# Rescheduling the retention branch and the second attention block across PE, ACT and DVE, with new PSUM bank assignments

A Trainium2 kernel in raw Bass, reviewed for correctness before it was run.

## The reference

~~~python
import math
import jax, jax.numpy as jnp
from jax import lax
import numpy as np
D_MODEL = 1024
BATCH = 1
SEQ = 256
DEPTH = 2
CHUNK = 64
Q_BLOCK = 128
EPS = 1e-6
DA_HEADS = 4
DA_HEAD_DIM = 32
DA_V_DIM = 2 * DA_HEAD_DIM
DA_WIDTH = DA_HEADS * DA_V_DIM
DA_QK = DA_HEADS * 2 * DA_HEAD_DIM
SSM_HEADS = 8
SSM_HEAD_DIM = 64
SSM_WIDTH = SSM_HEADS * SSM_HEAD_DIM
SSM_STATE = 64
SSM_GROUPS = 2
SSM_CONV = 4
SSM_CONV_CH = SSM_WIDTH + 2 * SSM_GROUPS * SSM_STATE
RET_HEADS = 4
RET_KEY_DIM = 64
RET_V_DIM = 64
RET_WIDTH = RET_HEADS * RET_V_DIM
RET_QK = RET_HEADS * RET_KEY_DIM
ROPE_BASE = 10000.0
MIX_WIDTH = DA_WIDTH + SSM_WIDTH + RET_WIDTH
IN_SIZES = (DA_QK, DA_QK, DA_WIDTH,
            SSM_WIDTH, SSM_CONV_CH, SSM_HEADS,
            RET_QK, RET_QK, RET_WIDTH, RET_WIDTH)
IN_TOTAL = sum(IN_SIZES)
REL_BUCKETS = 32
REL_MAX_DIST = 128
FFN_DENSE = 2752
N_EXPERTS = 8
TOP_K = 2
FFN_EXPERT = 3584
N_DENSE_LAYERS = (DEPTH + 1) // 2
N_MOE_LAYERS = DEPTH // 2
kernel_name = "hybrid_diffattn_ssd_retention_moe"
def _split_points():
    pts, acc = [], 0
    for n in IN_SIZES[:-1]:
        acc += n
        pts.append(acc)
    return pts
def rmsnorm(x, g):
    xf = x.astype(jnp.float32)
    y = xf * lax.rsqrt(jnp.mean(xf * xf, axis=-1, keepdims=True) + EPS)
    return (y * g.astype(jnp.float32)).astype(x.dtype)
def t5_bucket(rel):
    half = REL_BUCKETS // 2
    max_exact = half // 2
    ret = jnp.where(rel > 0, half, 0)
    n = jnp.abs(rel)
    nf = jnp.maximum(n, 1).astype(jnp.float32)
    large = max_exact + (jnp.log(nf / max_exact) / math.log(REL_MAX_DIST / max_exact)
                         * (half - max_exact)).astype(jnp.int32)
    large = jnp.minimum(large, half - 1)
    return ret + jnp.where(n < max_exact, n, large)
def rotary(u):
    s, dh = u.shape[1], u.shape[-1]
    inv = 1.0 / (ROPE_BASE ** (jnp.arange(0, dh, 2, dtype=jnp.float32) / dh))
    ang = jnp.arange(s, dtype=jnp.float32)[:, None] * inv[None, :]
    cos = jnp.cos(ang)[None, :, None, :]
    sin = jnp.sin(ang)[None, :, None, :]
    u1, u2 = u[..., : dh // 2], u[..., dh // 2:]
    return jnp.concatenate([u1 * cos - u2 * sin, u1 * sin + u2 * cos], axis=-1).astype(u.dtype)
def diff_attention(q, k, v, lam, lam_init, rel_table, head_gain):
    b, s = q.shape[:2]
    nblk = s // Q_BLOCK
    scale = DA_HEAD_DIM ** -0.5
    k_pos = jnp.arange(s)
    qb = q.reshape(b, nblk, Q_BLOCK, DA_HEADS, 2, DA_HEAD_DIM).transpose(1, 0, 2, 3, 4, 5)
    def block(args):
        q_blk, i = args
        q_pos = i * Q_BLOCK + jnp.arange(Q_BLOCK)
        bias = rel_table[t5_bucket(k_pos[None, :] - q_pos[:, None])]
        bias = bias.astype(jnp.float32).transpose(2, 0, 1)
        allowed = (k_pos[None, :] // CHUNK) <= (q_pos[:, None] // CHUNK)
        logits = jnp.einsum('bqhtd,bkhtd->bhtqk', q_blk, k).astype(jnp.float32) * scale
        logits = jnp.where(allowed, logits + bias[None, :, None], -jnp.inf)
        p = jax.nn.softmax(logits, axis=-1)
        attn = p[:, :, 0] - lam * p[:, :, 1]
        return jnp.einsum('bhqk,bkhe->bqhe', attn.astype(v.dtype), v)
    out = lax.map(block, (qb, jnp.arange(nblk)))
    out = out.transpose(1, 0, 2, 3, 4).reshape(b, s, DA_HEADS, DA_V_DIM)
    out = rmsnorm(out, head_gain) * (1.0 - lam_init)
    return out.reshape(b, s, DA_WIDTH)
def causal_dwconv(u, w, bias):
    c = u.shape[-1]
    y = lax.conv_general_dilated(u, w[:, None, :].astype(u.dtype), window_strides=(1,),
                                 padding=[(SSM_CONV - 1, 0)],
                                 dimension_numbers=('NWC', 'WIO', 'NWC'),
                                 feature_group_count=c)
    return y + bias
def ssd_mixer(z, xbc_raw, dt_raw, conv_w, conv_b, dt_bias, a_log, d_skip, norm_g):
    b, s, _ = z.shape
    nc = s // CHUNK
    rep = SSM_HEADS // SSM_GROUPS
    xbc = jax.nn.silu(causal_dwconv(xbc_raw, conv_w, conv_b))
    xs, bm, cm = jnp.split(xbc, [SSM_WIDTH, SSM_WIDTH + SSM_GROUPS * SSM_STATE], axis=-1)
    xs = xs.reshape(b, nc, CHUNK, SSM_HEADS, SSM_HEAD_DIM)
    bm = jnp.repeat(bm.reshape(b, nc, CHUNK, SSM_GROUPS, SSM_STATE), rep, axis=3)
    cm = jnp.repeat(cm.reshape(b, nc, CHUNK, SSM_GROUPS, SSM_STATE), rep, axis=3)
    dt = jax.nn.softplus(dt_raw.astype(jnp.float32) + dt_bias)
    a = (-jnp.exp(a_log) * dt).reshape(b, nc, CHUNK, SSM_HEADS).transpose(0, 3, 1, 2)
    a_cs = jnp.cumsum(a, axis=-1)
    xdt = xs * dt.reshape(b, nc, CHUNK, SSM_HEADS)[..., None]
    causal = jnp.tril(jnp.ones((CHUNK, CHUNK), dtype=bool))
    seg = a_cs[..., :, None] - a_cs[..., None, :]
    lmat = jnp.exp(jnp.where(causal, seg, -jnp.inf))
    cb = jnp.einsum('bclhn,bcshn->bhcls', cm, bm) * lmat
    y_diag = jnp.einsum('bhcls,bcshp->bclhp', cb, xdt)
    decay_states = jnp.exp(a_cs[..., -1:] - a_cs)
    states = jnp.einsum('bclhn,bhcl,bclhp->bchpn', bm, decay_states, xdt)
    chunk_decay = jnp.exp(a_cs[..., -1])
    def step(h, inp):
        st, dec = inp
        return h * dec[..., None, None] + st, h
    h0 = jnp.zeros((b, SSM_HEADS, SSM_HEAD_DIM, SSM_STATE), states.dtype)
    _, prev = lax.scan(step, h0, (states.transpose(1, 0, 2, 3, 4), chunk_decay.transpose(2, 0, 1)))
    prev = prev.transpose(1, 0, 2, 3, 4)
    y_off = jnp.einsum('bclhn,bchpn,bhcl->bclhp', cm, prev, jnp.exp(a_cs))
    y = (y_diag + y_off + xs * d_skip[:, None]).reshape(b, s, SSM_WIDTH)
    y = (y * jax.nn.silu(z)).reshape(b, s, SSM_GROUPS, SSM_WIDTH // SSM_GROUPS)
    y = rmsnorm(y, norm_g.reshape(SSM_GROUPS, SSM_WIDTH // SSM_GROUPS))
    return y.reshape(b, s, SSM_WIDTH)
def retention(q, k, v, g, head_gain):
    b, s, _ = q.shape
    nc = s // CHUNK
    q = rotary(q.reshape(b, s, RET_HEADS, RET_KEY_DIM))
    k = rotary(k.reshape(b, s, RET_HEADS, RET_KEY_DIM)) * (RET_KEY_DIM ** -0.5)
    v = v.reshape(b, nc, CHUNK, RET_HEADS, RET_V_DIM)
    q = q.reshape(b, nc, CHUNK, RET_HEADS, RET_KEY_DIM)
    k = k.reshape(b, nc, CHUNK, RET_HEADS, RET_KEY_DIM)
    log_gamma = jnp.log1p(-jnp.power(2.0, -5.0 - jnp.arange(RET_HEADS, dtype=jnp.float32)))
    idx = jnp.arange(CHUNK, dtype=jnp.float32)
    intra_decay = jnp.exp(log_gamma[:, None, None] * jnp.abs(idx[:, None] - idx[None, :]))
    scores = jnp.einsum('bclhd,bcshd->bhcls', q, k) * intra_decay[:, None]
    o_intra = jnp.einsum('bhcls,bcshe->bclhe', scores, v)
    key_decay = jnp.exp(log_gamma[:, None] * (CHUNK - 1 - idx)[None, :])
    kv = jnp.einsum('bcshd,hs,bcshe->bchde', k, key_decay, v)
    chunk_decay = jnp.exp(log_gamma * CHUNK)
    def step(state, kv_c):
        return state * chunk_decay[:, None, None] + kv_c, state
    s0 = jnp.zeros((b, RET_HEADS, RET_KEY_DIM, RET_V_DIM), kv.dtype)
    _, prev = lax.scan(step, s0, kv.transpose(1, 0, 2, 3, 4))
    prev = prev.transpose(1, 0, 2, 3, 4)
    query_decay = jnp.exp(log_gamma[:, None] * (idx + 1.0)[None, :])
    o_cross = jnp.einsum('bclhd,bchde,hl->bclhe', q, prev, query_decay)
    o = (o_intra + o_cross).reshape(b, s, RET_HEADS, RET_V_DIM)
    o = rmsnorm(o, head_gain).reshape(b, s, RET_WIDTH)
    return jax.nn.silu(g) * o
def swiglu(h, w_gate, w_up, w_down):
    return (jax.nn.silu(h @ w_gate) * (h @ w_up)) @ w_down
def moe_swiglu(h, router_w, e_gate, e_up, e_down):
    b, s, d = h.shape
    t = h.reshape(b * s, d)
    logits = (t @ router_w).astype(jnp.float32)
    top_val, top_idx = lax.top_k(logits, TOP_K)
    gates = jax.nn.softmax(top_val, axis=-1)
    combine = jnp.sum(jax.nn.one_hot(top_idx, N_EXPERTS, dtype=jnp.float32) * gates[..., None], axis=1)
    out = jnp.zeros_like(t)
    for e in range(N_EXPERTS):
        y = swiglu(t, e_gate[e], e_up[e], e_down[e])
        out = out + combine[:, e:e + 1].astype(t.dtype) * y
    return out.reshape(b, s, d)
def setup_inputs(seed: int = 0) -> dict:
    key = jax.random.key(seed)
    ks = jax.random.split(key, 32)
    f32 = jnp.float32
    nrm = lambda k, shape, sc: jax.random.normal(k, shape, f32) * sc
    gain = lambda k, shape: 1.0 + 0.02 * jax.random.normal(k, shape, f32)
    dt0 = jnp.exp(jax.random.uniform(ks[13], (DEPTH, SSM_HEADS), f32, math.log(1e-3), math.log(1e-1)))
    return {
        "x": nrm(ks[0], (BATCH, SEQ, D_MODEL), 1.0),
        "w_in": nrm(ks[1], (DEPTH, D_MODEL, IN_TOTAL), D_MODEL ** -0.5),
        "w_out": nrm(ks[2], (DEPTH, MIX_WIDTH, D_MODEL), MIX_WIDTH ** -0.5),
        "attn_norm": gain(ks[3], (DEPTH, D_MODEL)),
        "ffn_norm": gain(ks[4], (DEPTH, D_MODEL)),
        "final_norm": gain(ks[5], (D_MODEL,)),
        "rel_bias": nrm(ks[6], (REL_BUCKETS, DA_HEADS), 0.3),
        "lambda_q1": nrm(ks[7], (DEPTH, DA_HEAD_DIM), 0.1),
        "lambda_k1": nrm(ks[8], (DEPTH, DA_HEAD_DIM), 0.1),
        "lambda_q2": nrm(ks[9], (DEPTH, DA_HEAD_DIM), 0.1),
        "lambda_k2": nrm(ks[10], (DEPTH, DA_HEAD_DIM), 0.1),
        "da_head_norm": gain(ks[11], (DEPTH, DA_V_DIM)),
        "conv_w": nrm(ks[12], (DEPTH, SSM_CONV, SSM_CONV_CH), SSM_CONV ** -0.5),
        "conv_b": nrm(ks[14], (DEPTH, SSM_CONV_CH), 0.02),
        "dt_bias": dt0 + jnp.log(-jnp.expm1(-dt0)),
        "a_log": jnp.log(jax.random.uniform(ks[15], (DEPTH, SSM_HEADS), f32, 1.0, 16.0)),
        "d_skip": 1.0 + 0.1 * jax.random.normal(ks[16], (DEPTH, SSM_HEADS), f32),
        "ssm_norm": gain(ks[17], (DEPTH, SSM_WIDTH)),
        "ret_head_norm": gain(ks[18], (DEPTH, RET_V_DIM)),
        "w_gate": nrm(ks[19], (N_DENSE_LAYERS, D_MODEL, FFN_DENSE), D_MODEL ** -0.5),
        "w_up": nrm(ks[20], (N_DENSE_LAYERS, D_MODEL, FFN_DENSE), D_MODEL ** -0.5),
        "w_down": nrm(ks[21], (N_DENSE_LAYERS, FFN_DENSE, D_MODEL), FFN_DENSE ** -0.5),
        "router_w": nrm(ks[22], (N_MOE_LAYERS, D_MODEL, N_EXPERTS), D_MODEL ** -0.5),
        "e_gate": nrm(ks[23], (N_MOE_LAYERS, N_EXPERTS, D_MODEL, FFN_EXPERT), D_MODEL ** -0.5),
        "e_up": nrm(ks[24], (N_MOE_LAYERS, N_EXPERTS, D_MODEL, FFN_EXPERT), D_MODEL ** -0.5),
        "e_down": nrm(ks[25], (N_MOE_LAYERS, N_EXPERTS, FFN_EXPERT, D_MODEL), FFN_EXPERT ** -0.5),
    }
def reference(x, w_in, w_out, attn_norm, ffn_norm, final_norm, rel_bias,
              lambda_q1, lambda_k1, lambda_q2, lambda_k2, da_head_norm,
              conv_w, conv_b, dt_bias, a_log, d_skip, ssm_norm, ret_head_norm,
              w_gate, w_up, w_down, router_w, e_gate, e_up, e_down):
    b, s, _ = x.shape
    split_pts = _split_points()
    for layer in range(DEPTH):
        h = rmsnorm(x, attn_norm[layer])
        proj = h @ w_in[layer]
        (da_q, da_k, da_v, ssm_z, ssm_xbc, ssm_dt,
         ret_q, ret_k, ret_v, ret_g) = jnp.split(proj, split_pts, axis=-1)
        lam_init = 0.8 - 0.6 * math.exp(-0.3 * layer)
        lam = (jnp.exp(jnp.sum(lambda_q1[layer] * lambda_k1[layer]).astype(jnp.float32))
               - jnp.exp(jnp.sum(lambda_q2[layer] * lambda_k2[layer]).astype(jnp.float32)) + lam_init)
        out_a = diff_attention(da_q.reshape(b, s, DA_HEADS, 2, DA_HEAD_DIM),
                               da_k.reshape(b, s, DA_HEADS, 2, DA_HEAD_DIM),
                               da_v.reshape(b, s, DA_HEADS, DA_V_DIM),
                               lam, lam_init, rel_bias, da_head_norm[layer])
        out_b = ssd_mixer(ssm_z, ssm_xbc, ssm_dt, conv_w[layer], conv_b[layer], dt_bias[layer],
                          a_log[layer], d_skip[layer], ssm_norm[layer])
        out_c = retention(ret_q, ret_k, ret_v, ret_g, ret_head_norm[layer])
        mix = jnp.concatenate([out_a.astype(x.dtype), out_b.astype(x.dtype), out_c.astype(x.dtype)], axis=-1)
        x = x + mix @ w_out[layer]
        h = rmsnorm(x, ffn_norm[layer])
        if layer % 2 == 0:
            i = layer // 2
            x = x + swiglu(h, w_gate[i], w_up[i], w_down[i])
        else:
            i = layer // 2
            x = x + moe_swiglu(h, router_w[i], e_gate[i], e_up[i], e_down[i])
    return rmsnorm(x, final_norm)
_drawn_inputs = setup_inputs
def setup_inputs(seed=0):
    import zlib
    import numpy as np
    out = dict(_drawn_inputs(seed))
    spreads = {}
    factors = {'final_norm': 7.312,
     'lambda_k2': 12.552,
     'ret_head_norm': 4.657,
     'ffn_norm': 3.086,
     'lambda_q1': 3.01,
     'lambda_k1': 3.033,
     'da_head_norm': 7.601,
     'conv_b': 2.722,
     'ssm_norm': 3.908}
    for name, (base, spread) in spreads.items():
        noise = np.random.default_rng([zlib.crc32(name.encode()), seed]).standard_normal(out[name].shape)
        drawn = base * np.exp(spread * noise) if base else spread * noise
        out[name] = __import__('jax').numpy.asarray(drawn.astype(out[name].dtype))
    for name, factor in factors.items():
        out[name] = (out[name] * factor).astype(out[name].dtype)
    return out
~~~

## The kernel before

This version passed the check below.

Parts that the change does not touch are left out, as marked.

~~~python
import math
from contextlib import ExitStack
import numpy as np
import concourse.bass as bass
from concourse import mybir
from concourse.alu_op_type import AluOpType as ALU
F32 = mybir.dt.float32
F32R = mybir.dt.float32r
I32 = mybir.dt.int32
U32 = mybir.dt.uint32
ACT = mybir.ActivationFunctionType
AX = mybir.AxisListType
P = 128
D = 1024
S = 256
TB = S // P
KC = D // P
DEPTH = 2
EPS = 1e-6
CHUNK = 64
DA_H, DA_D = 4, 32
SSM_H, SSM_G, SSM_N, SSM_P = 8, 2, 64, 64
HG = SSM_H // SSM_G
SSM_W = SSM_H * SSM_P
CONV = 4
CONV_CH = SSM_W + 2 * SSM_G * SSM_N
CC = CONV_CH // P
RET_H, RET_D = 4, 64
IN_TOTAL = 3 * 256 + SSM_W + CONV_CH + SSM_H + 4 * 256
BUCKETS = 32
FFN = 2752
NE = 8
FE = 3584
DA_OFF, SSM_OFF, RET_OFF = 0, 256, 768
UW = 2048
NST, NSP = 6, 3
KH = KC // 2
TW = 512
C_Z = 768
C_XBC = C_Z + SSM_W
C_DT = C_XBC + CONV_CH
C_RQ = C_DT + SSM_H
RANGES = [(C_XBC, 512, 512), (C_XBC + 512, 264, 256), (0, 512, 512), (C_RQ, 512, 0), (512, 512, 0),
          (C_RQ + 512, 512, 0), (1024, 256, 0)]
NR = len(RANGES)
R_XS, R_BCD, R_QK, R_RQK, R_VZ, R_RVG, R_Z = range(NR)
OUT_PAIRS = (3, 0, 1, 2)
CONV_PARTS = range(0, 4), range(4, 6)
DENSE = [(f, min(TW, FFN - f)) for f in range(0, FFN, TW)]
ND = len(DENSE)
ET = FE // TW
ROWS = dict(dt_bias=(0, 8), a_log=(8, 8), d_skip=(16, 8), ret=(24, 64), da=(88, 64), lam=(152, 128), ssm=(280, 512))
ROW_W = 792
SKEW = 512
# ... lines 55 to 103 left out
EU = expert_units()
NEU = len(EU)
assert NEU % NST == 0 and NEU % NSP == 0
HEAD = 2
# ... lines 108 to 118 left out
UNITS = plan()
U0 = len(UNITS)
FIRST = {u: i for i, u in enumerate(UNITS)}
def trunk(nc, a):
    ctx = ExitStack()
    with ctx:
        def sb(name, shape, dt=F32, stack=ctx):
            return stack.enter_context(nc.sbuf_tensor(name, shape, dt))
        def sem(name):
            return ctx.enter_context(nc.semaphore(name))
# ... lines 129 to 205 left out
        ps = ctx.enter_context(nc.psum_tensor("ps", [P, 8, 512], F32))
        skew = nc.dram_tensor("skew_scratch", (DA_H, P + 1, SKEW), F32, kind="Internal").ap()
# ... lines 208 to 255 left out
        def logits(tb):
            w = P * (tb + 1)
            flat = xn.rearrange("p b d -> p (b d)") if tb else big[:, 0:8 * w]
            return flat.rearrange("p (i k) -> p i k", i=8)
        def map_t(tb):
            return big[:, 0:8 * P] if tb else score_t[:, 6 * P:10 * P]
        def after(kind, layer, t, half=1):
# ... lines 263 to 265 left out
        COMB = (2, 3, 6, 7)
        ALL_ROWS = [(b, 4 + b) for b in range(4)]
        RET_ROWS, DA_ROWS, SSM_ROWS = [(3, 4)], [(0, 5)], [(1, 6), (2, 7)]
# ... lines 269 to 315 left out
        def _(pool):
# ... lines 317 to 321 left out
            pool.dma_start(conv_par.rearrange("p l c w -> p (l c w)"), a["p_conv"]).then_inc(s["par_in"], 16)
            pool.dma_start(ret_w.rearrange("p h c -> p (h c)"), a["c_ret"]).then_inc(s["par_in"], 16)
            pool.dma_start(score_t[:, 0:384], a["c_mask"]).then_inc(s["par_in"], 16)
            pool.wait_ge(s["bias_copied"], 1)
            pool.dma_start(skew[:, 0:P, :].rearrange("h p w -> p h w"), big.rearrange("p (h w) -> p h w", h=DA_H)) \
# ... lines 327 to 338 left out
        def _(act):
            act.dma_start(const[:], a["c_const"]).then_inc(s["const_in"], 16)
            act.dma_start(gains.rearrange("p n k -> p (n k)"), a["p_gains"]).then_inc(s["const_in"], 16)
            nxt = [0]
            def split_hi(n=1):
                for _ in range(n):
                    u = nxt[0]
# ... lines 346 to 352 left out
                    nc.scalar.activation(w_hi[p0:p0 + np_, u % NSP, 0:cols], stage[p0:p0 + np_, u % NST, 0:cols],
                                         ACT.Copy).then_inc(hi_done, 1)
            def copy(out, in_):
                return nc.scalar.activation(out, in_, ACT.Copy)
            def norm_roots(m):
# ... lines 358 to 369 left out
            def transposed_hi(first, pairs, gain):
                for i, (b, bank) in enumerate(pairs):
# ... lines 372 to 376 left out
                    last.then_inc(s["hi_t"], 1)
            def evict(layer, r):
                pair = 2 * (r % 2)
                act.wait_ge(used, after("in", layer, r))
# ... lines 381 to 392 left out
                else:
# ... lines 394 to 396 left out
                    last = copy(dst[:, 1, :], ps[:, pair + 1, 0:w])
                last.then_inc(s["evicted"], 1)
            def ssd_tap(c, part):
                act.wait_ge(s["evicted"], NR * c + part + 1)
                act.wait_ge(s["par_in"], 16 * 5)
                for cc in CONV_PARTS[part]:
# ... lines 403 to 413 left out
            def ssd_tokens(c):
# ... lines 415 to 417 left out
                for i, (dst, src) in enumerate(((xs[:, 0, :], ps[:, 7, :]), (xs[:, 1, :], ps[:, 4, :]),
                                                (b_tok[:], ps[:, 5, 0:P]))):
                    act.wait_ge(s["xs_t"], 3 * c + i + 1)
                    copy(dst, src).then_inc(s["xs_read"], 1)
            def ssd_weights(c):
                for q in range(4):
# ... lines 424 to 434 left out
            def ssd_state(c):
                act.wait_ge(s["st_done"], c + 1)
                copy(state[:], ps[:, 4, 0:HG * SSM_P]).then_inc(s["st_read"], 1)
            def ret_gate(c):
                act.wait_ge(s["evicted"], NR * c + R_RVG + 1)
                nc.scalar.activation(rvg[:, :, 256:512], rvg[:, :, 256:512], ACT.Silu).then_inc(s["g_silu"], 1)
            def ssd_gate(c):
                act.wait_ge(s["evicted"], NR * (c + 1))
                nc.scalar.activation(vz[:, :, 256:768], vz[:, :, 256:768], ACT.Silu).then_inc(s["z_silu"], 1)
            def ssd_norm(c):
                act.wait_ge(s["y_ready"], c + 1)
                for tb in range(TB):
                    for g in range(SSM_G):
                        i = 2 * tb + g
                        sl = slice(256 * g, 256 * g + 256)
                        last = nc.scalar.activation(xs[:, tb, sl], xdt[:, tb, sl], ACT.Square,
                                                    accum_out=y_ss[:, i:i + 1])
                last.then_inc(s["y_sq"], 1)
            def ssd_root(c):
                act.wait_ge(s["y_ms_ready"], c + 1)
                nc.scalar.activation(y_ms, y_ms, ACT.Sqrt).then_inc(s["y_root"], 1)
            def ret_transposed(c):
                act.wait_ge(s["rt_done"], c + 1)
                for i in range(2):
                    last = copy(r_t[:, 2 * i:2 * i + 2, :], ps[:, 2 + i, :].rearrange("p (c t) -> p c t", c=2))
                last.then_inc(s["rt_read"], 1)
            def ret_out(c):
                act.wait_ge(s["ro_done"], c + 1)
                copy(raw_flat[:, 0:512], ps[:, 3, :]).then_inc(s["ro_read"], 1)
            def ret_root(c):
                act.wait_ge(s["r_ms_ready"], c + 1)
                nc.scalar.activation(r_ms, r_ms, ACT.Sqrt).then_inc(s["r_root"], 1)
            def attend_exp(c, tb):
                n = 2 * c + tb
                act.wait_ge(s["lg_ready"], n + 1)
                for i in range(8):
                    blk = logits(tb)[:, i, :]
                    last = nc.scalar.activation(blk, blk, ACT.Exp, bias=n_max[tb][:, i:i + 1],
                                                accum_out=p_sum[tb][:, i:i + 1])
                last.then_inc(s["p_exp"], 1)
            def attend_maps(c, tb):
                n = 2 * c + tb
                act.wait_ge(s["at_t"], n + 1)
                for i in range(tb + 1):
                    last = copy(map_t(tb)[:, i * 512:(i + 1) * 512], ps[:, i, :])
                last.then_inc(s["at_read"], 1)
            def attend_rows(c, tb):
                n = 2 * c + tb
                act.wait_ge(s["ao_done"], n + 1)
                act.wait_ge(s["at_ready"], n + 1)
                for h in range(DA_H):
                    last = nc.scalar.activation(qk_flat[:, 256 * tb + 64 * h:256 * tb + 64 * h + 64],
                                                ps[:, (1, 2)[tb], 64 * h:64 * h + 64], ACT.Copy,
                                                scale=p_inv[tb][:, 2 * h:2 * h + 1])
                last.then_inc(s["ao_read"], 1)
            def attend_root(c):
                act.wait_ge(s["a_ms_ready"], c + 1)
                nc.scalar.activation(a_ms, a_ms, ACT.Sqrt).then_inc(s["a_root"], 1)
            def parameters():
                act.wait_ge(s["lam_in"], 1)
                nc.scalar.activation(lam_e, lam_sum, ACT.Exp)
                for layer in range(DEPTH):
                    last = nc.scalar.activation(row(layer, "a_log"), row(layer, "a_log"), ACT.Exp)
                last.then_inc(s["lam_exp"], 1)
            for c in range(DEPTH):
                norm_roots(2 * c)
                if c:
                    split_hi(2)
                else:
                    split_hi(1)
                    act.wait_ge(s["const_in"], 32)
                transposed_hi(12 * c, ALL_ROWS[:2], 2 * c)
                if c == 0:
                    split_hi(1)
                transposed_hi(12 * c + 2, ALL_ROWS[2:], 2 * c)
                if c == 0:
                    split_hi(1)
                    parameters()
                split_hi(1)
                evict(c, R_XS)
                split_hi(1)
                ssd_tap(c, 0)
                if c == 0:
                    act.wait_ge(s["bias_rows"], 1)
                    for h in range(DA_H):
                        last = copy(big[:, h * SKEW:(h + 1) * SKEW], ps[:, 4 + h, :])
                    last.then_inc(s["bias_copied"], 1)
                split_hi(1)
                evict(c, R_BCD)
                split_hi(1)
                ssd_tap(c, 1)
                ssd_decay(c)
                ssd_silu(c, 0)
                split_hi(1)
                evict(c, R_QK)
                split_hi(1)
                ssd_silu(c, 1)
                split_hi(1)
                attend_exp(c, 0)
                evict(c, R_RQK)
                split_hi(1)
                split_hi(1)
                attend_exp(c, 1)
                evict(c, R_VZ)
                split_hi(1)
                ret_transposed(c)
                ssd_tokens(c)
                attend_maps(c, 0)
                split_hi(1)
                ssd_weights(c)
                evict(c, R_RVG)
                split_hi(1)
                attend_rows(c, 0)
                ret_gate(c)
                split_hi(1)
                ssd_state(c)
                evict(c, R_Z)
                split_hi(1)
                ssd_gate(c)
                attend_maps(c, 1)
                ret_out(c)
                attend_rows(c, 1)
                ret_root(c)
                ssd_norm(c)
                attend_root(c)
                transposed_hi(12 * c + 4, RET_ROWS, None)
                transposed_hi(12 * c + 5, DA_ROWS, None)
                ssd_root(c)
                transposed_hi(12 * c + 6, SSM_ROWS, None)
                split_hi(1)
                norm_roots(2 * c + 1)
                split_hi(1)
                transposed_hi(12 * c + 8, ALL_ROWS, 2 * c + 1)
                split_hi(2)
                if c == 0:
                    for t in range(ND):
                        cols = (4 if DENSE[t][1] == TW else 2) * S
                        split_hi(2)
                        act.wait_ge(used, after("gate", 0, t))
                        if t >= 1:
                            act.wait_ge(s["hid_ready"], t)
                        nc.scalar.activation(sil[:, 0:cols], ps[:, 0:2, :].rearrange("p b c -> p (b c)")[:, 0:cols],
                                             ACT.Silu).then_inc(s["silu_done"], 1)
                        split_hi(2)
                        act.wait_ge(s["hid_ready"], t + 1)
                        if t >= 2:
                            act.wait_ge(used, after("down", 0, t - 2))
                        copy(hid_hi[:, t % 2, 0:cols], hid[:, 0:cols]).then_inc(s["hid_hi_done"], 1)
                        if t >= 1:
                            split_hi(2)
            def split(q, j):
                at = (U0 + j) % NST
                act.wait_ge(landed[at], (q * (NEU // NST) + ((U0 + j) // NST + 1)) * 16)
                act.wait_ge(used, q * NEU + (U0 + j - NSP + 1))
                copy(w_hi[:, (U0 + j) % NSP, :], stage[:, at, :]).then_inc(hi_done, 1)
            act.wait_ge(s["rows_ready"], 5 * DEPTH)
            copy(xn_hi[:], xn[:]).then_inc(s["xn_hi_done"], 1)
            for j in range(NSP):
                split(0, j)
# ... lines 594 to 606 left out
            def expert(q, last):
                for j, kind, t, half in step_units(last):
                    if j == NEU - 1:
                        act.wait_ge(used, q * NEU + (U0 + NEU))
                        for i in range(2):
                            copy(y_hi[:, i * TW:(i + 1) * TW], ps[:, 4 + i, :]).then_inc(s["y_hi_done"], 1)
                    if kind == "gate" and half == 1:
                        gate_silu(q + j // NEU, t)
                    if (kind == "gate" and half == 1 and t >= 1) or (kind, t, half) == ("down", ET - 2, 0):
                        turned = t - 1 if kind == "gate" else ET - 1
                        act.wait_ge(s["hid_t"], q * ET + (turned + 1))
                        copy(hid_hi[:, turned % 2, 0:TW], ps[:, 2, :]).then_inc(s["hid_hi_done"], 1)
                    if j + NSP < NEU or not last:
                        split(q, j + NSP)
# ... lines 621 to 640 left out
        def _(dve):
# ... lines 642 to 673 left out
            def transposed_lo(first, pairs, gain):
                for i, (b, bank) in enumerate(pairs):
# ... lines 676 to 683 left out
                    last.then_inc(s["hT_ready"], 1)
            def per_head(v, heads, width):
                return v.rearrange("p (h o) -> p h o", o=1).to_broadcast([P, heads, width])
            def ssd_dt(c):
                dve.wait_ge(s["evicted"], NR * c + R_BCD + 1)
                flat = dt_raw.rearrange("p b h -> p (b h)")
                rb = row(c, "dt_bias").rearrange("p (o h) -> p o h", o=1).to_broadcast([P, TB, SSM_H])
# ... lines 691 to 725 left out
            def ssd_inputs(c):
# ... lines 727 to 732 left out
                dve.wait_ge(s["exp_cum"], c + 1)
                tt(heads[4], heads[2], per_head(exp_suffix, SSM_H, SSM_P), ALU.mult).then_inc(s["dec_ready"], 1)
                skip = per_head(row(c, "d_skip"), SSM_H, SSM_P)
                for tb in range(TB):
# ... lines 737 to 765 left out
                            y_ms[:, 2 * tb + g:2 * tb + g + 1], row(c, "ssm")[:, 256 * g:256 * g + 256],
                            ALU.mult, ALU.mult)
                last.then_inc(s["rows_ready"], 1)
            def ret_rotate(c):
                dve.wait_ge(s["evicted"], NR * c + R_RQK + 1)
                u = rqk.rearrange("p b (h n d) -> p b h n d", h=8, n=2)
                rot = raw_flat[:, 0:1024].rearrange("p (b h n d) -> p b h n d", b=TB, h=8, n=2)
                tmp = raw_flat[:, 1024:1536].rearrange("p (b h d) -> p b h d", b=TB, h=8)
                wide = [P, TB, 8, 32]
                tt(rot[:, :, :, 0, :], u[:, :, :, 0, :], cos.to_broadcast(wide), ALU.mult)
                tt(rot[:, :, :, 1, :], u[:, :, :, 0, :], sin.to_broadcast(wide), ALU.mult)
                link(tt(tmp, u[:, :, :, 1, :], sin.to_broadcast(wide), ALU.mult))
                link(tt(rot[:, :, :, 0, :], rot[:, :, :, 0, :], tmp, ALU.subtract))
                link(tt(tmp, u[:, :, :, 1, :], cos.to_broadcast(wide), ALU.mult))
                tt(rot[:, :, :, 1, :], rot[:, :, :, 1, :], tmp, ALU.add).then_inc(s["rot_ready"], 1)
            def ret_decay(c, heads):
                for h in heads:
                    dve.wait_ge(s["sc_done"], RET_H * c + h + 1)
                    tt(score_t[:, h * 384:(h + 1) * 384], ps[:, 2 + h % 2, 0:384], ret_w[:, h, :],
                       ALU.mult).then_inc(s["sc_read"], 1)
            def head_norm(o, sq, ms, gain, ready, root, c):
                link(tt(sq, o, o, ALU.mult))
                link(nc.vector.reduce_sum(ms, sq.rearrange("p (n d) -> p n d", d=64), axis=AX.X))
                nc.vector.tensor_scalar(ms, ms, 1.0 / 64, EPS, ALU.mult, ALU.add).then_inc(s[ready], 1)
                dve.wait_ge(s[root], c + 1)
                link(nc.vector.reciprocal(ms, ms))
                o3 = o.rearrange("p (n d) -> p n d", d=64)
                link(tt(o3, o3, per_head(ms, 8, 64), ALU.mult))
                return o3, gain.rearrange("p (o d) -> p o d", o=1).to_broadcast([P, 8, 64])
            def ret_out(c):
                dve.wait_ge(s["ro_read"], c + 1)
                o3, g = head_norm(raw_flat[:, 0:512], raw_flat[:, 512:1024], r_ms, row(c, "ret"),
                                  "r_ms_ready", "r_root", c)
                link(tt(o3, o3, g, ALU.mult))
                dve.wait_ge(s["g_silu"], c + 1)
                tt(xn[:, :, RET_OFF:RET_OFF + 256], raw_flat[:, 0:512].rearrange("p (b d) -> p b d", b=TB),
                   rvg[:, :, 256:512], ALU.mult).then_inc(s["rows_ready"], 1)
            def attend_logits(c, tb):
# ... lines 804 to 826 left out
            def attend_out(c):
                dve.wait_ge(s["ao_read"], 2 * c + 2)
                o3, g = head_norm(qk_flat[:, 0:512], qk_flat[:, 512:1024], a_ms, row(c, "da"),
                                  "a_ms_ready", "a_root", c)
# ... lines 831 to 850 left out
            for c in range(DEPTH):
# ... lines 852 to 872 left out
                ssd_conv(c, 1, 2)
                ssd_softplus(c)
                ssd_conv(c, 1, 1)
                ssd_conv(c, 1, 0)
                split_lo(1)
                if c == 0:
                    dve.wait_ge(s["skew_in"], 16 * 8)
                    link(tt(bias[:], bias[:], score_t[:, 0:384].rearrange("p (o c) -> p o c", o=1)
                            .to_broadcast([P, DA_H, 384]), ALU.add))
                split_lo(1)
                attend_logits(c, 0)
                split_lo(1)
                attend_logits(c, 1)
                ret_rotate(c)
                split_lo(1)
                split_lo(2)
                ssd_masks(c)
                attend_maps(c, 0)
                ssd_inputs(c)
                split_lo(1)
                ssd_weights(c)
                split_lo(1)
                attend_maps(c, 1)
                split_lo(1)
                ret_decay(c, (0, 1))
                ret_decay(c, (2, 3))
                ssd_out(c)
                ret_out(c)
                attend_out(c)
                transposed_lo(12 * c + 4, RET_ROWS, None)
                transposed_lo(12 * c + 5, DA_ROWS, None)
                ssd_norm(c)
                split_lo(1)
                transposed_lo(12 * c + 6, SSM_ROWS, None)
                split_lo(1)
                for r in range(2):
                    if r == 0:
                        dve.wait_ge(s["out_first"], 2 * c + 1)
                    else:
                        dve.wait_ge(used, after("out", c, OUT_PAIRS[-1], 0))
                    for tb in range(TB):
                        xx = x[:, tb, r * TW:(r + 1) * TW]
                        last = tt(xx, xx, ps[:, 2 * r + tb, :], ALU.add)
                    last.then_inc(s["x_ready"], 1)
                norm_rows(2 * c + 1)
                split_lo(1)
                transposed_lo(12 * c + 8, ALL_ROWS, 2 * c + 1)
                split_lo(2)
                if c == 0:
                    for t in range(ND):
                        cols = (4 if DENSE[t][1] == TW else 2) * S
                        split_lo(3)
                        dve.wait_ge(used, after("up", 0, t))
# ... lines 926 to 936 left out
                    for n in range(2):
                        if n == 0:
                            dve.wait_ge(s["out_first"], 2)
                        else:
                            dve.wait_ge(used, after("down", 0, ND - 1))
                        for tb in range(TB):
# ... lines 943 to 1060 left out
        def _(pe):
# ... lines 1062 to 1067 left out
            def mm3(out, lhs, rhs, start, stop):
                mm(out, lhs[0], rhs[0], start, False)
                mm(out, lhs[0], rhs[1], False, False)
                return mm(out, lhs[1], rhs[0], False, stop)
            def mm(out, lhsT, rhs, start=True, stop=True):
                return nc.tensor.matmul(out, lhsT, rhs, start=start, stop=stop, skip_group_check=True)
            def transpose_rows(pairs):
# ... lines 1075 to 1082 left out
            def h_all(k):
                return [h[:, k, :] for h in (hT_hi, hT_lo)]
            def project(c, r, half):
                pair = 2 * (r % 2)
                c0, width, tcols = RANGES[r]
                if r >= 2 and half == 0:
                    pe.wait_ge(s["evicted"], NR * c + r - 1)
                    if r == R_RVG:
                        pe.wait_ge(s["rt_read"], c + 1)
# ... lines 1092 to 1111 left out
            def ssd_first(c):
# ... lines 1113 to 1115 left out
                mm(ps[:, 4, 8:16], tri_le, a_dt[:, 1, :])
                mm(ps[:, 4, 16:24], tri_gt, a_dt[:, 0, :]).then_inc(s["cum_done"], 1)
                pe.wait_ge(s["conv_silu"], 2 * (c + 1))
                for g in range(SSM_G):
# ... lines 1120 to 1130 left out
                pe.wait_ge(s["cb_read"], c + 1)
                nc.tensor.transpose(ps[:, 5, 0:P], xbc[:, 4, 0:P], ident).then_inc(s["xs_t"], 1)
            def ssd_rowcum(c):
                for q in range(4):
# ... lines 1135 to 1137 left out
                    for j in range(HG):
                        h = HG * g + j
                        last = mm(ps[:, (6, 7, 4, 5)[q], j * P:(j + 1) * P],
                                  a_dt[:, tb, h:h + 1].to_broadcast([P, P]), tri_le)
                    last.then_inc(s["rowcum"], 1)
            def ssd_second(c):
                pe.wait_ge(s["m_ready"], 4 * c + 4)
                pe.wait_ge(s["dec_ready"], c + 1)
                for g in range(SSM_G):
                    last = mm(ps[64 * g:64 * g + 64, 4, 0:256], b_tok[:, 64 * g:64 * g + 64],
                              xdec[:, 256 * g:256 * g + 256])
                last.then_inc(s["st_done"], 1)
                for tb in range(TB):
                    for h in range(SSM_H):
                        i = 8 * tb + h
                        last = mm(ps[:, 6 + tb, 64 * h:64 * h + 64], big[:, i * P:(i + 1) * P],
                                  xdt[:, tb, 64 * h:64 * h + 64])
                last.then_inc(s["ydiag"], 1)
            def ssd_offset(c):
                pe.wait_ge(s["st_read"], c + 1)
                for g in range(SSM_G):
                    last = mm(ps[:, 5 - g, 0:256], xbc[64 * g:64 * g + 64, 5, P:S], state[64 * g:64 * g + 64, :])
                last.then_inc(s["yoff"], 1)
            def toeplitz():
                pe.wait_ge(s["hT_ready"], 4)
                pe.wait_ge(s["onehot_in"], 32)
                for h in range(DA_H):
                    last = mm(ps[:, 4 + h, :], qk_t[0:BUCKETS, 2, h:h + 1].to_broadcast([BUCKETS, P]),
                              qk_t[0:BUCKETS, 0:2, :].rearrange("p a b -> p (a b)"))
                last.then_inc(s["bias_rows"], 1)
            def ret_turn(c):
                pe.wait_ge(s["evicted"], NR * c + R_RQK + 1)
                pe.wait_ge(s["rot_ready"], c + 1)
                rot = raw_flat[:, 0:1024].rearrange("p (b d) -> p b d", b=TB)
                for i in range(4):
                    for tb in range(TB):
                        at = (i % 2) * S + tb * P
                        last = nc.tensor.transpose(ps[:, 2 + i // 2, at:at + P], rot[:, tb, i * P:(i + 1) * P], ident)
                last.then_inc(s["rt_done"], 1)
            def ret_scores(c, heads):
                pe.wait_ge(s["rt_read"], c + 1)
                pe.wait_ge(s["evicted"], NR * c + R_RVG + 1)
                for h in heads:
                    rr, ch, bank = slice(64 * (h % 2), 64 * (h % 2) + 64), h // 2, 2 + h % 2
                    if h >= 2:
                        pe.wait_ge(s["sc_read"], RET_H * c + h - 1)
                    mm(ps[:, bank, 0:S], r_t[rr, 2 + ch, 0:P], r_t[rr, ch, :])
                    mm(ps[:, bank, S:S + P], r_t[rr, 2 + ch, P:S], r_t[rr, ch, P:S]).then_inc(s["sc_done"], 1)
            def ret_values(c):
                pe.wait_ge(s["sc_read"], RET_H * (c + 1))
                for h in range(RET_H):
                    sc = score_t[:, h * 384:(h + 1) * 384]
                    v = [rvg[:, tb, 64 * h:64 * h + 64] for tb in range(TB)]
                    mm(ps[:, 3, 64 * h:64 * h + 64], sc[:, 0:P], v[0])
                    out = ps[:, 3, 256 + 64 * h:256 + 64 * h + 64]
                    mm(out, sc[:, P:S], v[0], True, False)
                    last = mm(out, sc[:, S:S + P], v[1], False, True)
                last.then_inc(s["ro_done"], 1)
            def attend_scores(c, tb):
                w = P * (tb + 1)
                if tb == 0:
                    pe.wait_ge(s["bias_copied"], 1)
                    pe.wait_ge(s["evicted"], NR * c + R_QK + 1)
                else:
                    pe.wait_ge(s["sc_free"], 2 * c + 1)
                for i in range(8):
                    rr = slice(32 * (i % 4), 32 * (i % 4) + 32)
                    last = mm(ps[:, 4 + i % 4, (i // 4) * w:(i // 4 + 1) * w], qk_t[rr, i // 4, tb * P:(tb + 1) * P], qk_t[rr, 2 + i // 4, 0:w])
                last.then_inc(s["a_sc"], 1)
            def attend_turn(c, tb):
                pe.wait_ge(s["at_ready"], 2 * c + tb + 1)
                pe.wait_ge(s["evicted"], NR * c + (R_VZ, R_Z)[tb] + 1)
                if tb:
                    pe.wait_ge(s["ao_read"], 2 * c + 1)
                for i in range(DA_H * (tb + 1)):
                    h, kb = divmod(i, tb + 1)
                    last = nc.tensor.transpose(ps[:, i // 4, (i % 4) * P:(i % 4 + 1) * P],
                                               logits(tb)[:, 2 * h, kb * P:(kb + 1) * P], ident)
                last.then_inc(s["at_t"], 1)
            def attend_values(c, tb):
                pe.wait_ge(s["at_read"], 2 * c + tb + 1)
                for h in range(DA_H):
                    for kb in range(tb + 1):
                        i = h * (tb + 1) + kb
                        last = mm(ps[:, (1, 2)[tb], 64 * h:64 * h + 64], map_t(tb)[:, i * P:(i + 1) * P],
                                  vz[:, kb, 64 * h:64 * h + 64], kb == 0, kb == tb)
                last.then_inc(s["ao_done"], 1)
            def project_out(c, i):
                pe.wait_ge(s["hT_ready"], 12 * c + 4 + i + 1)
                b = OUT_PAIRS[i]
                w = unit(D)
                for n in range(2):
                    for tb in range(TB):
                        for k in range(2):
                            last = mm3(ps[:, 2 * n + tb, :], h_cols(2 * b + k, tb),
                                       [v[:, k, n * TW:(n + 1) * TW] for v in w], i == 0 and k == 0, i == 3 and k == 1)
                    if i == 3 and n == 0:
                        last.then_inc(s["out_first"], 1)
                last.then_inc(used, 1)
            def dense(c):
                for t in range(ND + 1):
                    if t < ND:
                        width = DENSE[t][1]
                        cols = range(0, TW, P) if width == TW else (0, width - P)
                        for base, read in ((0, "silu_done"), (2, "hid_ready")):
                            if t >= 1:
# ... lines 1244 to 1254 left out
                    if t >= 1:
# ... lines 1256 to 1258 left out
                        for half in range(2):
                            w = unit(D)
                            rr = slice(0, P) if full or half == 0 else slice(P // 2, P)
                            chunks = [(2 * half, 0), (2 * half + 1, 1)] if full else [(half, 0)]
                            end = tt_ == ND - 1 and half == 1
                            for n in range(2):
                                for i, k in chunks:
                                    for tb in range(TB):
                                        hh = [v[rr, tt_ % 2, i * S + tb * P:i * S + (tb + 1) * P]
                                              for v in (hid_hi, hid_lo)]
                                        last = mm3(ps[:, 4 + 2 * tb + n, :], hh,
                                                   [v[rr, k, n * TW:(n + 1) * TW] for v in w],
                                                   tt_ == 0 and i == 0, end)
                                if end and n == 0:
# ... lines 1273 to 1275 left out
            for c in range(DEPTH):
                pe.wait_ge(s["rows_ready"], 5 * c + 1)
                transpose_rows(ALL_ROWS)
                project(c, R_XS, 0)
                project(c, R_XS, 1)
                if c == 0:
                    toeplitz()
                project(c, R_BCD, 0)
                project(c, R_BCD, 1)
                project(c, R_QK, 0)
                project(c, R_QK, 1)
                project(c, R_RQK, 0)
                attend_scores(c, 0)
                project(c, R_RQK, 1)
                attend_scores(c, 1)
                project(c, R_VZ, 0)
                project(c, R_VZ, 1)
                ret_turn(c)
                ssd_first(c)
                project(c, R_RVG, 0)
                attend_turn(c, 0)
                ssd_rowcum(c)
                project(c, R_RVG, 1)
                attend_values(c, 0)
                project(c, R_Z, 0)
                ret_scores(c, (0, 1))
                ssd_second(c)
                project(c, R_Z, 1)
                ret_scores(c, (2, 3))
                ssd_offset(c)
                attend_turn(c, 1)
                ret_values(c)
                attend_values(c, 1)
                pe.wait_ge(s["y_read"], c + 1)
                pe.wait_ge(s["rows_ready"], 5 * c + 2)
                transpose_rows(RET_ROWS)
                pe.wait_ge(s["rows_ready"], 5 * c + 3)
                transpose_rows(DA_ROWS)
                project_out(c, 0)
                pe.wait_ge(s["rows_ready"], 5 * c + 4)
                transpose_rows(SSM_ROWS)
                project_out(c, 1)
                project_out(c, 2)
                project_out(c, 3)
                pe.wait_ge(s["rows_ready"], 5 * c + 5)
                transpose_rows(ALL_ROWS)
                if c == 0:
                    dense(c)
            pe.wait_ge(s["hT_ready"], 12 * DEPTH)
            w = unit(NE)
            for k in range(KC):
# ... lines 1327 to 1329 left out
            for tb in range(TB):
                last = nc.tensor.transpose(ps[:, 1, tb * NE:(tb + 1) * NE], logit_t[0:NE, tb * P:(tb + 1) * P],
                                           ident[0:NE, 0:NE])
            last.then_inc(s["logit_done"], 1)
            pe.wait_ge(s["gap_ready"], 1)
            mm(ps[:, 0, 0:NE], tri_lt, mask2[:, 0, :])
            mm(ps[:, 0, NE:2 * NE], ones, mask2[:, 0, :], True, False)
            mm(ps[:, 0, NE:2 * NE], tri_lt, mask2[:, 1, :], False, True)
            mm(ps[:, 0, 16:24], ones, mask2[:, 0, :], True, False)
            mm(ps[:, 0, 16:24], ones, mask2[:, 1, :], False, True).then_inc(s["pos_done"], 1)
            pe.wait_ge(s["xn_lo_done"], 1)
            def gather(q):
# ... lines 1342 to 1356 left out
            def up_or_gate(q, j):
# ... lines 1358 to 1360 left out
                if half == 0:
                    pe.wait_ge(s["silu_done" if kind == "gate" else "hid_ready"], q * ET + (ND + t))
                if kind == "gate" and t % ET == 0:
                    pe.wait_ge(s["gath_ready"], q * 2 + (2 * (j // NEU) + half + 1))
# ... lines 1365 to 1424 left out
INPUTS = ("x", "w_in", "w_out", "final_norm", "rel_bias", "w_gate", "w_up", "w_down", "router_w", "e_gate", "e_up",
          "e_down")
def kernel(**inputs):
# ... lines 1428 to 1439 left out
    aps = {n: nc.dram_tensor(n + "_dram", v.shape, mybir.dt.from_np(v.dtype), kind="ExternalInput").ap()
           for n, v in arrays.items()}
    aps["out"] = nc.dram_tensor("out_dram", (1, S, D), F32, kind="ExternalOutput").ap()
# ... lines 1443 to 1446 left out
~~~

## The change

The change brings the retention branch forward in each layer so its rows are ready sooner for the output projection. Each head's scores get their own PSUM bank (0 to 3), so heads 0 and 1 can run right after `ssd_first`, and heads 2 and 3 after the first half of the last input projection. Attention's second transposed map moves to banks 2 and 3 and the retention output to bank 1. The second half of `R_Z` and its eviction follow later, and DVE normalises and splits the retention rows before the SSD and attention tails finish.

~~~diff
--- before.py
+++ after.py
@@ -459,9 +459,9 @@
                     last = copy(r_t[:, 2 * i:2 * i + 2, :], ps[:, 2 + i, :].rearrange("p (c t) -> p c t", c=2))
                 last.then_inc(s["rt_read"], 1)
             def ret_out(c):
                 act.wait_ge(s["ro_done"], c + 1)
-                copy(raw_flat[:, 0:512], ps[:, 3, :]).then_inc(s["ro_read"], 1)
+                copy(raw_flat[:, 0:512], ps[:, 1, :]).then_inc(s["ro_read"], 1)
             def ret_root(c):
                 act.wait_ge(s["r_ms_ready"], c + 1)
                 nc.scalar.activation(r_ms, r_ms, ACT.Sqrt).then_inc(s["r_root"], 1)
             def attend_exp(c, tb):
@@ -475,9 +475,9 @@
             def attend_maps(c, tb):
                 n = 2 * c + tb
                 act.wait_ge(s["at_t"], n + 1)
                 for i in range(tb + 1):
-                    last = copy(map_t(tb)[:, i * 512:(i + 1) * 512], ps[:, i, :])
+                    last = copy(map_t(tb)[:, i * 512:(i + 1) * 512], ps[:, 2 * tb + i, :])
                 last.then_inc(s["at_read"], 1)
             def attend_rows(c, tb):
                 n = 2 * c + tb
                 act.wait_ge(s["ao_done"], n + 1)
@@ -547,15 +547,15 @@
                 attend_rows(c, 0)
                 ret_gate(c)
                 split_hi(1)
                 ssd_state(c)
-                evict(c, R_Z)
-                split_hi(1)
-                ssd_gate(c)
                 attend_maps(c, 1)
                 ret_out(c)
+                evict(c, R_Z)
+                ssd_gate(c)
                 attend_rows(c, 1)
                 ret_root(c)
+                split_hi(1)
                 ssd_norm(c)
                 attend_root(c)
                 transposed_hi(12 * c + 4, RET_ROWS, None)
                 transposed_hi(12 * c + 5, DA_ROWS, None)
@@ -780,9 +780,9 @@
                 tt(rot[:, :, :, 1, :], rot[:, :, :, 1, :], tmp, ALU.add).then_inc(s["rot_ready"], 1)
             def ret_decay(c, heads):
                 for h in heads:
                     dve.wait_ge(s["sc_done"], RET_H * c + h + 1)
-                    tt(score_t[:, h * 384:(h + 1) * 384], ps[:, 2 + h % 2, 0:384], ret_w[:, h, :],
+                    tt(score_t[:, h * 384:(h + 1) * 384], ps[:, h, 0:384], ret_w[:, h, :],
                        ALU.mult).then_inc(s["sc_read"], 1)
             def head_norm(o, sq, ms, gain, ready, root, c):
                 link(tt(sq, o, o, ALU.mult))
                 link(nc.vector.reduce_sum(ms, sq.rearrange("p (n d) -> p n d", d=64), axis=AX.X))
@@ -887,20 +887,20 @@
                 split_lo(1)
                 split_lo(2)
                 ssd_masks(c)
                 attend_maps(c, 0)
+                ret_decay(c, (0, 1))
                 ssd_inputs(c)
                 split_lo(1)
                 ssd_weights(c)
                 split_lo(1)
+                ret_decay(c, (2, 3))
                 attend_maps(c, 1)
                 split_lo(1)
-                ret_decay(c, (0, 1))
-                ret_decay(c, (2, 3))
+                ret_out(c)
                 ssd_out(c)
-                ret_out(c)
+                transposed_lo(12 * c + 4, RET_ROWS, None)
                 attend_out(c)
-                transposed_lo(12 * c + 4, RET_ROWS, None)
                 transposed_lo(12 * c + 5, DA_ROWS, None)
                 ssd_norm(c)
                 split_lo(1)
                 transposed_lo(12 * c + 6, SSM_ROWS, None)
@@ -1175,22 +1175,21 @@
                         last = nc.tensor.transpose(ps[:, 2 + i // 2, at:at + P], rot[:, tb, i * P:(i + 1) * P], ident)
                 last.then_inc(s["rt_done"], 1)
             def ret_scores(c, heads):
                 pe.wait_ge(s["rt_read"], c + 1)
-                pe.wait_ge(s["evicted"], NR * c + R_RVG + 1)
+                pe.wait_ge(s["evicted"], NR * c + (R_VZ if heads[0] == 0 else R_RVG) + 1)
                 for h in heads:
-                    rr, ch, bank = slice(64 * (h % 2), 64 * (h % 2) + 64), h // 2, 2 + h % 2
-                    if h >= 2:
-                        pe.wait_ge(s["sc_read"], RET_H * c + h - 1)
+                    rr, ch, bank = slice(64 * (h % 2), 64 * (h % 2) + 64), h // 2, h
                     mm(ps[:, bank, 0:S], r_t[rr, 2 + ch, 0:P], r_t[rr, ch, :])
                     mm(ps[:, bank, S:S + P], r_t[rr, 2 + ch, P:S], r_t[rr, ch, P:S]).then_inc(s["sc_done"], 1)
             def ret_values(c):
                 pe.wait_ge(s["sc_read"], RET_H * (c + 1))
+                pe.wait_ge(s["ao_read"], 2 * c + 1)
                 for h in range(RET_H):
                     sc = score_t[:, h * 384:(h + 1) * 384]
                     v = [rvg[:, tb, 64 * h:64 * h + 64] for tb in range(TB)]
-                    mm(ps[:, 3, 64 * h:64 * h + 64], sc[:, 0:P], v[0])
-                    out = ps[:, 3, 256 + 64 * h:256 + 64 * h + 64]
+                    mm(ps[:, 1, 64 * h:64 * h + 64], sc[:, 0:P], v[0])
+                    out = ps[:, 1, 256 + 64 * h:256 + 64 * h + 64]
                     mm(out, sc[:, P:S], v[0], True, False)
                     last = mm(out, sc[:, S:S + P], v[1], False, True)
                 last.then_inc(s["ro_done"], 1)
             def attend_scores(c, tb):
@@ -1205,18 +1204,18 @@
                     last = mm(ps[:, 4 + i % 4, (i // 4) * w:(i // 4 + 1) * w], qk_t[rr, i // 4, tb * P:(tb + 1) * P], qk_t[rr, 2 + i // 4, 0:w])
                 last.then_inc(s["a_sc"], 1)
             def attend_turn(c, tb):
                 pe.wait_ge(s["at_ready"], 2 * c + tb + 1)
-                pe.wait_ge(s["evicted"], NR * c + (R_VZ, R_Z)[tb] + 1)
-                if tb:
-                    pe.wait_ge(s["ao_read"], 2 * c + 1)
+                pe.wait_ge(s["sc_read"], RET_H * c + (1, 4)[tb])
                 for i in range(DA_H * (tb + 1)):
                     h, kb = divmod(i, tb + 1)
-                    last = nc.tensor.transpose(ps[:, i // 4, (i % 4) * P:(i % 4 + 1) * P],
+                    last = nc.tensor.transpose(ps[:, 2 * tb + i // 4, (i % 4) * P:(i % 4 + 1) * P],
                                                logits(tb)[:, 2 * h, kb * P:(kb + 1) * P], ident)
                 last.then_inc(s["at_t"], 1)
             def attend_values(c, tb):
                 pe.wait_ge(s["at_read"], 2 * c + tb + 1)
+                if tb == 0:
+                    pe.wait_ge(s["sc_read"], RET_H * c + 2)
                 for h in range(DA_H):
                     for kb in range(tb + 1):
                         i = h * (tb + 1) + kb
                         last = mm(ps[:, (1, 2)[tb], 64 * h:64 * h + 64], map_t(tb)[:, i * P:(i + 1) * P],
@@ -1291,21 +1290,21 @@
                 project(c, R_VZ, 0)
                 project(c, R_VZ, 1)
                 ret_turn(c)
                 ssd_first(c)
+                ret_scores(c, (0, 1))
                 project(c, R_RVG, 0)
                 attend_turn(c, 0)
                 ssd_rowcum(c)
                 project(c, R_RVG, 1)
                 attend_values(c, 0)
                 project(c, R_Z, 0)
-                ret_scores(c, (0, 1))
+                ret_scores(c, (2, 3))
                 ssd_second(c)
-                project(c, R_Z, 1)
-                ret_scores(c, (2, 3))
-                ssd_offset(c)
                 attend_turn(c, 1)
                 ret_values(c)
+                project(c, R_Z, 1)
+                ssd_offset(c)
                 attend_values(c, 1)
                 pe.wait_ge(s["y_read"], c + 1)
                 pe.wait_ge(s["rows_ready"], 5 * c + 2)
                 transpose_rows(RET_ROWS)
~~~

## The check

The check is the build for the chip, then a run in the instruction-level simulator with its race detector on. The run must end, and the outputs must be finite and agree with the reference within bounds. The ways it can end:

A. it passes
B. a data race: two accesses to the same memory (SBUF, PSUM or DRAM) that nothing orders, a PSUM bank conflict among them
C. a semaphore race: a wait that different increments can meet, or an increment or clear that is not ordered with a wait and can change what the wait sees
D. deadlock or hang: instructions wait on each other for ever, whether the build finds the cycle, the simulator stops, or the run times out
E. NaN or inf turns up in an output or on the way
F. wrong values: finite, but they differ from the reference by more than the check allows
G. a read of memory that was never written or still holds another tile's data, or an access out of bounds
H. the build refuses the kernel: no space, an operand or instruction that the hardware rules do not allow, or a check of the builder such as low-precision accumulation
I. the chip stops the program with an error

## The review, before the run

**Score banks.** `ret_scores(c, (0, 1))` writes banks 0 and 1 after `evicted >= 7c+5`, so `R_VZ` has been read. `attend_turn(c, 0)` reuses bank 0 after `sc_read >= 4c+1`, and `attend_values(c, 0)` reuses bank 1 after `sc_read >= 4c+2`. Heads 2 and 3 use banks 2 and 3 after `evicted >= 7c+6`, which covers `R_RVG`. `attend_turn(c, 1)` takes those banks after `sc_read >= 4c+4`. Safe.

**Map banks.** `attend_maps` on ACT reads `2 * tb + i`, matching the transposes. `attend_values(c, 1)` overwrites bank 2 only after `at_read >= 2c+2`. Safe.

**score_t.** `map_t(0)` is columns 768:1280, overlapping heads 2 and 3. `ret_decay(c, (2, 3))` waits for `sc_done >= 4c+3`, which PE raises after `attend_values(c, 0)`. Heads 0 and 1 use 0:768 only. Safe.

**big and xn.** `map_t(1)` overwrites `big` after `at_t`, which follows `ssd_second` on PE. DVE `ret_out` writes columns 768:1024 of each `xn` row. Those are logit blocks 3 and 7, and `attend_turn` reads only the even blocks. Safe.

**Weight units.** Layer 0 has 14 input units and 4 output units, with `NSP = 3`. ACT's 16th split needs `used >= 13`, which is `R_Z` half 0. The moved 17th needs 14, which is `R_Z` half 1, and it now sits after `evict(c, R_Z)`. Neither forms a cycle.

**Bank 1 and `R_Z`.** `ret_values` now writes bank 1 between the two `R_Z` halves. `evict` contains `ps[:, pair + 1, 0:w]`; if `R_Z` takes that branch, its second token block is still accumulating in bank 1. `project(c, R_Z, 1)` would then also write bank 1 unordered with ACT's `ret_out` copy, since no visible PE wait names `ro_read`. The project body is not shown. Two 256-wide token blocks fit in bank 0. The old code had an `ao_read` wait in `attend_turn(c, 1)` for bank 1 and shows none before `R_Z`, which favours bank 0 alone. This remains a real doubt.

**DVE and ACT order in the tail.** This deserves the least trust. DVE now runs:

`ret_out(c)`, `ssd_out(c)`, `transposed_lo(12 * c + 4, RET_ROWS, None)`, `attend_out(c)`.

ACT runs:

`ret_root(c)`, `split_hi(1)`, `ssd_norm(c)`, `attend_root(c)`, `transposed_hi(12 * c + 4, RET_ROWS, None)`.

- `transposed_lo` forms the low part of a value whose high part `transposed_hi` writes, so it must wait for `hi_t`. Its wait is not shown. However, PE waits only on `hT_ready` before reading both parts, so the `hi_t` increment has to be consumed in `transposed_lo`.
- For layer 0 it needs `hi_t >= 5`, which ACT raises in `transposed_hi(4, RET_ROWS, None)`.
- ACT must first pass `attend_root`, with `act.wait_ge(s["a_ms_ready"], c + 1)`, that is, 1.
- The only producer of `a_ms_ready` is `head_norm` inside DVE's `attend_out`, which is now queued behind `transposed_lo`.

DVE waits for ACT at `hi_t`, and ACT waits for DVE at `a_ms_ready`. Both queues are in order, so neither can skip ahead. PE then stops in `project_out(c, 0)` on `hT_ready >= 5`.

Previously `attend_out` came before this `transposed_lo`, so `a_ms_ready` was raised first. ACT's relative order of `attend_root` and `transposed_hi` did not move with it. The earlier waits (`r_root`, `y_ready`, `z_silu`, `ao_read`) can all be met, so layer 0 reaches this point and stops.

Shapes, dtypes and arithmetic of the moved operations are unchanged.

A 2%, B 15%, C 1%, D 78%, E 0.5%, F 2%, G 0.5%, H 0.5%, I 0.5%

Forecast: D

## The result

The version deadlocked.

~~~text
DeadlockException: Deadlock detected!
simulate(): machine quiescent with 35 timeline(s) still parked — deadlock:
  core 0 I-1194: parked on SemWait { wait: SyncWait { sync_type: semaphore, id: 182, ant_name: Some("a_ms_ready"), wait_mode: sem_ge_imm, wait_value: Some(1), wait_reg: None }, receive_overhead_ns: 8 }
  core 0 I-1196: parked on DeviceAcquire { device: Engine { engine: Activation, component: WAIT_STAGE }, role: OTHER, parts: DeviceParts { mask: 65535, mode: 0 } }
  core 0 I-1197: parked on DeviceAcquire { device: Engine { engine: Activation, component: WAIT_STAGE }, role: OTHER, parts: DeviceParts { mask: 65535, mode: 0 } }
  core 0 I-1199: parked on DeviceAcquire { device: Engine { engine: Activation, component: WAIT_STAGE }, role: OTHER, parts: DeviceParts { mask: 65535, mode: 0 } }
  core 0 I-1200: parked on DeviceAcquire { device: Engine { engine: Activation, component: WAIT_STAGE }, role: OTHER, parts: DeviceParts { mask: 65535, mode: 0 } }
  core 0 I-1202: parked on DeviceAcquire { device: Engine { engine: Activation, component: WAIT_STAGE }, role: OTHER, parts: DeviceParts { mask: 65535, mode: 0 } }
  core 0 I-1204: parked on DeviceAcquire { device: Engine { engine: Activation, component: WAIT_STAGE }, role: OTHER, parts: DeviceParts { mask: 65535, mode: 0 } }
  core 0 I-1205: parked on DeviceAcquire { device: Engine { engine: Activation, component: WAIT_STAGE }, role: OTHER, parts: DeviceParts { mask: 65535, mode: 0 } }
  core 0 I-1207: parked on DeviceAcquire { device: Engine { engine: Activation, component: WAIT_STAGE }, role: OTHER, parts: DeviceParts { mask: 65535, mode: 0 } }
  core 0 I-2899: parked on SemWait { wait: SyncWait { sync_type: semaphore, id: 132, ant_name: Some("hi_t"), wait_mode: sem_ge_imm, wait_value: Some(5), wait_reg: None }, receive_overhead_ns: 7 }
  core 0 I-2900: parked on DeviceAcquire { device: Engine { engine: DVE, component: WAIT_STAGE }, role: OTHER, parts: DeviceParts { mask: 65535, mode: 0 } }
  core 0 I-2902: parked on DeviceAcquire { device: Engine { engine: DVE, component: WAIT_STAGE }, role: OTHER, parts: DeviceParts { mask: 65535, mode: 0 } }
  core 0 I-2904: parked on DeviceAcquire { device: Engine { engine: DVE, component: WAIT_STAGE }, role: OTHER, parts: DeviceParts { mask: 65535, mode: 0 } }
  core 0 I-2906: parked on DeviceAcquire { device: Engine { engine: DVE, component: WAIT_STAGE }, role: OTHER, parts: DeviceParts { mask: 65535, mode: 0 } }
  core 0 I-2908: parked on DeviceAcquire { device: Engine { engine: DVE, component: WAIT_STAGE }, role: OTHER, parts: DeviceParts { mask: 65535, mode: 0 } }
[cut]
~~~

## The repair

A later version passed the same check. Against the failing version:

~~~diff
--- before.py
+++ after.py
@@ -550,20 +550,20 @@
                 ssd_state(c)
                 attend_maps(c, 1)
                 ret_out(c)
                 evict(c, R_Z)
                 ssd_gate(c)
                 attend_rows(c, 1)
                 ret_root(c)
                 split_hi(1)
                 ssd_norm(c)
+                transposed_hi(12 * c + 4, RET_ROWS, None)
                 attend_root(c)
-                transposed_hi(12 * c + 4, RET_ROWS, None)
                 transposed_hi(12 * c + 5, DA_ROWS, None)
                 ssd_root(c)
                 transposed_hi(12 * c + 6, SSM_ROWS, None)
                 split_hi(1)
                 norm_roots(2 * c + 1)
                 split_hi(1)
                 transposed_hi(12 * c + 8, ALL_ROWS, 2 * c + 1)
                 split_hi(2)
                 if c == 0:
~~~

## Why

The cause is a change in DVE order that ACT's order did not follow. In the failing version the DVE loop runs, in code order:

- `ret_out(c)`
- `ssd_out(c)`
- `transposed_lo(12 * c + 4, RET_ROWS, None)`
- `attend_out(c)`

The ACT loop runs, in code order:

- `ret_root(c)`
- `split_hi(1)`
- `ssd_norm(c)`
- `attend_root(c)`
- `transposed_hi(12 * c + 4, RET_ROWS, None)`

In layer 0, ACT reaches `attend_root` first, and its `act.wait_ge(s["a_ms_ready"], c + 1)` asks for 1. The increment of `a_ms_ready` is in `head_norm`, called with that name from `attend_out` on DVE. `attend_out` stands behind `transposed_lo(4, RET_ROWS, None)` in DVE's program.

That `transposed_lo` is parked on `hi_t` at 5. Most of its body is left out, but the tool shows the wait, and 5 fits `first` = 4 plus one.

The count agrees. ACT's two calls on `ALL_ROWS[:2]` and `ALL_ROWS[2:]` cover four pairs, so `hi_t` stands at 4. `RET_ROWS` is one pair, and its `transposed_hi` would raise the count to 5, but that call stands behind `attend_root` in ACT's program.

So the increment ACT needs lies after DVE's wait, and the increment DVE needs lies after ACT's wait. The printed part of the tool's text shows these two semaphore waits: I-1194 on `a_ms_ready` with `wait_value: Some(1)`, and I-2899 on `hi_t` with `wait_value: Some(5)`. The other lines printed are instructions held at the Activation and DVE `WAIT_STAGE`.

Before the change, DVE ran `attend_out(c)` ahead of `transposed_lo(12 * c + 4, RET_ROWS, None)`. `a_ms_ready` was therefore raised before DVE asked for `hi_t` at 5, and ACT's order matched.

The repair moves one ACT line: `transposed_hi(12 * c + 4, RET_ROWS, None)` now precedes `attend_root(c)`. ACT needs PE's retention transposes for it. PE issues them after `y_read` and `rows_ready` at 5c+2, and `ret_out` on DVE raises the latter ahead of `transposed_lo`.

ACT then raises `hi_t` to 5, DVE leaves `transposed_lo` and enters `attend_out`, and `a_ms_ready` releases `attend_root`. This removes the cycle itself: no wait was dropped and no threshold lowered. Layer 1 uses the same loop body, so the move covers its pair of waits as well. The failing run stopped in layer 0.

The repair leaves the bank moves, the changed `sc_read` and `ao_read` waits, the later `project(c, R_Z, 1)`, the moved `evict(c, R_Z)` and the moved `split_hi(1)` as they were. They stayed in a version that passed, and none of them holds either of the two waits in the cycle. The DVE order stayed too: it fails only together with the ACT order that the repair changed.

Moving `attend_out(c)` back ahead of the retention `transposed_lo` should also restore a consistent order, at the cost of the earlier split of the retention rows; not run.

The evidence does not show where PE was parked, because the tool's text is cut. The places that raise `y_read` lie in lines left out.

## On a chip

The chip would hang too, because each engine waits for an increment that lies later in the other's instruction stream. This rests on the order in the code and on the Trainium skill's page "TensorE: Matmul & The Clock Gate", which describes the ScalarE and VectorE queues as strict FIFO; its page "Debugging Trainium Hangs" lists unsatisfiable semaphore waits among the causes of a hang.

## The review in hindsight

The review was right. The deciding step was to write out the tail of both programs side by side and notice that "ACT's relative order of `attend_root` and `transposed_hi` did not move with it." It also inferred the hidden `hi_t` wait in `transposed_lo` from the fact that PE relies on `hT_ready` alone, and it predicted both values the tool printed, 1 and 5.

One side statement is probably wrong: "PE then stops in `project_out(c, 0)` on `hT_ready >= 5`." Before `project_out(c, 0)`, PE meets `pe.wait_ge(s["rows_ready"], 5 * c + 3)`. PE takes the attention rows after that wait, and `attend_out` on DVE produces them behind the stalled `transposed_lo`. PE should therefore stop there, earlier than stated. The tool's text is cut before it can confirm this, and the forecast did not depend on it.

The doubt about bank 1 and `R_Z` was marked as a doubt and kept below the deadlock. The repaired version kept those lines and passed with the race detector on.

## What to carry to other kernels

When a stage is moved in one engine's program, list the waits and increments of every engine that exchanges semaphores with it, in code order, and check each pair of crossings. If engine X waits for Y before producing what Y needs, then Y must produce what X needs before it waits for X. When a value is built by two engines in two halves, such as `transposed_hi` and `transposed_lo` here, check, whenever one half moves, whether the other half has to move past the matching neighbours too.
